# A change to a kernel

A Trainium2 kernel in Tile for eight cores. Each change is traced through the code before it is run; then its result is given, and at the end why.

## The inputs

From the reference program:

~~~python
D_MODEL = 1024
BATCH = 1
SEQ = 1024
DEPTH = 1
SSM_EXPAND = 2
SSM_D_INNER = SSM_EXPAND * D_MODEL
SSM_HEAD_DIM = 64
SSM_HEADS = SSM_D_INNER // SSM_HEAD_DIM
SSM_GROUPS = 4
SSM_HEADS_PER_GROUP = SSM_HEADS // SSM_GROUPS
SSM_D_STATE = 128
SSM_CONV = 4
SSM_CHUNK = 128
SSM_BC_DIM = SSM_GROUPS * SSM_D_STATE
SSM_CONV_DIM = SSM_D_INNER + 2 * SSM_BC_DIM
SSM_NORM_GROUP = SSM_D_INNER // SSM_GROUPS
SSM_DT_MIN = 0.001
SSM_DT_MAX = 0.1
LRU_WIDTH = 1280
LRU_BLOCKS = 10
LRU_BLOCK = LRU_WIDTH // LRU_BLOCKS
LRU_CONV = 4
LRU_C = 8.0
FFN_HIDDEN = -(-8 * D_MODEL // (3 * 256)) * 256
RMS_EPS = 1e-6
N_GATES = 2 * D_MODEL
IN_PROJ_DIM = N_GATES + SSM_D_INNER + SSM_CONV_DIM + SSM_HEADS + 2 * LRU_WIDTH
IN_SPLITS = (
    N_GATES,
    N_GATES + SSM_D_INNER,
    N_GATES + SSM_D_INNER + SSM_CONV_DIM,
    N_GATES + SSM_D_INNER + SSM_CONV_DIM + SSM_HEADS,
    N_GATES + SSM_D_INNER + SSM_CONV_DIM + SSM_HEADS + LRU_WIDTH,
)
~~~

The reference program's inputs, by name, type and shape, before any split over the cores:

~~~text
x: bfloat16 [1, 1024, 1024]
norm1_w: bfloat16 [1, 1024]
w_in: bfloat16 [1, 1024, 9760]
b_branch_gate: bfloat16 [1, 2048]
ssm_conv_w: bfloat16 [1, 4, 3072]
ssm_conv_b: bfloat16 [1, 3072]
ssm_dt_bias: bfloat16 [1, 32]
ssm_a_log: bfloat16 [1, 32]
ssm_d: bfloat16 [1, 32]
ssm_norm_w: bfloat16 [1, 2048]
w_out_ssm: bfloat16 [1, 2048, 1024]
lru_conv_w: bfloat16 [1, 4, 1280]
lru_conv_b: bfloat16 [1, 1280]
lru_w_r: bfloat16 [1, 10, 128, 128]
lru_b_r: bfloat16 [1, 1280]
lru_w_i: bfloat16 [1, 10, 128, 128]
lru_b_i: bfloat16 [1, 1280]
lru_lambda: bfloat16 [1, 1280]
w_out_lru: bfloat16 [1, 1280, 1024]
w_out: bfloat16 [1, 1024, 1024]
norm2_w: bfloat16 [1, 1024]
w_ffn_in: bfloat16 [1, 1024, 5632]
w_ffn_out: bfloat16 [1, 2816, 1024]
norm_f_w: bfloat16 [1024]
~~~

## The kernel

This version passes the check below. Lines that stand in the diff are not repeated here, as marked.

~~~python
from concourse import mybir
import concourse.bass as bass
from concourse.kernels.custom_comms.mesh import (
# ... lines 4 to 9 stand in the diff
BF = mybir.dt.bfloat16
F32 = mybir.dt.float32
EPS = 1e-6
GROUPS = [list(range(8))]
KB = 1024
def input_shard_spec():
    return {}
def kernel(tc, ins, outs):
    nc = tc.nc
    pid = nc.partition_id()
    with tc.sbuf_pool(name="cst", bufs=1) as cst_p, tc.sbuf_pool(name="mem", bufs=1) as mem, \
            tc.psum_pool(name="psb", bufs=3) as psb_p, tc.psum_pool(name="pss", bufs=2) as pss_p:
        with tc.manual_schedule(engines={ET.PE, ET.Activation, ET.DVE, ET.SP}):
            body(tc, nc, pid, ins, outs, cst_p, mem, psb_p, pss_p)
def body(tc, nc, pid, ins, outs, cst_p, mem, psb_p, pss_p):
    grp = pid // 2
    quad = pid // 4
    out = outs[0]
    V, S, G, T, SY = nc.vector, nc.scalar, nc.gpsimd, nc.tensor, nc.sync
    def big(name):
        return psb_p.tile([128, 1024], F32, name=name, tag="big")
    def sm(shape, dt, name):
        return pss_p.tile(shape, dt, name=name, tag="sm")
    def at(off_kb, shape, dt, name):
# ... lines 34 to 75 stand in the diff
    ident_f = cst([128, 128], F32, "ident_f")
    G.affine_select(out=ident_f[:], in_=ones_f[:], pattern=[[-1, 128]], compare_op=ALU.is_equal,
                    fill=0.0, base=0, channel_multiplier=1)
# ... lines 79 to 97 stand in the diff
    ni2 = cst([128, 32], BF, "ni2")
    V.tensor_scalar(ni2[:], i2[:], -1.0, None, op0=ALU.mult)
    ones = cst([128, 128], BF, "ones")
# ... lines 101 to 196 stand in the diff
    V.tensor_tensor(x1[:], pdt[:], dtb[:].unsqueeze(1).to_broadcast([128, 8, 4]), op=ALU.add)
    V.tensor_scalar(e1[:], x1[:], -1.0, None, op0=ALU.mult)
# ... lines 199 to 219 stand in the diff
    V.tensor_tensor(hl[:, 32:64], csb[:, 0, :], hl[:, 0:32], op=ALU.subtract)
    dec = cst([128, 32], F32, "dec")
    V.tensor_tensor(dec[:], csb[:, 1, :], csb[:, 0, :], op=ALU.subtract)
# ... lines 223 to 260 stand in the diff
    zs = at(162, [128, 2, 1024], BF, "zs")
    cbm = at(166, [128, 1024], BF, "cbm")
    bt = at(168, [128, 8, 128], BF, "bt")
# ... lines 264 to 295 stand in the diff
        pe = big("pe")
        for c in range(8):
            j = 4 * c + h
            sl = slice(128 * c, 128 * c + 128)
            T.matmul(pe[:, sl], i2[:, j:j + 1].to_broadcast([128, 128]), csr[:], start=True, stop=True)
        pl = big("pl")
        for c in range(8):
            j = 4 * c + h
            sl = slice(128 * c, 128 * c + 128)
            T.matmul(pl[:, sl], i2[:, j:j + 1].to_broadcast([128, 128]), csr[:], start=True, stop=False)
            T.matmul(pl[:, sl], csr[:], ni2[:, j:j + 1].to_broadcast([128, 128]), start=False, stop=False)
# ... lines 307 to 313 stand in the diff
        for c in range(4):
            for q in range(2):
                T.transpose(pxt[:, c, 128 * q:128 * q + 128], xs[:, q, 128 * (4 * g + c):128 * (4 * g + c) + 128], ident[:])
        pv = pxt[:].rearrange("p c (h e) -> p (c h) e", h=4)
        gs = slice(4 * g, 4 * g + 4)
        for dst, sc in ((xde, dtd), (xdt, dt)):
# ... lines 320 to 332 stand in the diff
            T.matmul(p_[:, 128 * c:128 * c + 128], bt[:, c, :], xde[:, c, 128 * q:128 * q + 128], start=True, stop=True)
        return p_
    def recur(q, p_):
        V.tensor_copy(st[:, 1, 128 * q:128 * q + 128], p_[:, 0:128])
        for c in range(1, 7):
            for hh in range(2):
                h = 2 * q + hh
# ... lines 340 to 354 stand in the diff
    rcvL = at(12, [128, 8, 2, 128], BF, "rcvL")
    sndG = at(16, [128, 8, 2, 128], BF, "sndG")
    rcvG = at(20, [128, 8, 2, 128], BF, "rcvG")
    def a2a(rcv, snd):
        tile_mesh_alltoall_device(tc, rcv[:].rearrange("p r a t -> p r (a t)"), snd[:].rearrange("p r a t -> p r (a t)"),
                                  replica_groups=GROUPS)
    def lru_gates(b):
        pg = []
        for m in range(2):
            p_ = big("pri")
            for hf in range(2):
                T.matmul(p_[:, 512 * hf:512 * hf + 512], wr[:, 2 * b + m, :], us[b][:, 512 * hf:512 * hf + 512], start=True, stop=True)
            pg.append(p_)
        thr = at(116, [128, 1024], F32, "thr%d" % b)
# ... lines 369 to 376 stand in the diff
    def lru_v(b, thi, tt, aa):
        v = at([128, 100][b], [128, 1024], F32, "v%d" % b)
        V.tensor_tensor(v[:], aa[:], aa[:], op=ALU.mult)
        V.scalar_tensor_tensor(v[:], v[:], 1.0, tt[:], op0=ALU.add, op1=ALU.mult)
        V.scalar_tensor_tensor(thi[:], thi[:], 1.0, us[b][:], op0=ALU.add, op1=ALU.mult)
        return v
    def ydiag(q):
        py = big("py")
        for c in range(8):
            sl = slice(128 * c, 128 * c + 128)
            for hh in range(2):
                h = 2 * q + hh
                T.matmul(py[64 * hh:64 * hh + 64, sl], xdt[:, c, 64 * h:64 * h + 64], Lh[h][:, sl],
                         start=True, stop=(c == 0))
            if c > 0:
                for hh in range(2):
                    h = 2 * q + hh
                    T.matmul(py[64 * hh:64 * hh + 64, sl], st[:, c, 64 * h:64 * h + 64], Eh[h][:, sl],
                             start=False, stop=True)
# ... lines 396 to 418 stand in the diff
        thi, tt, aa = g
        V.tensor_tensor(thi[:], thi[:], sq[:], op=ALU.mult)
# ... lines 421 to 432 stand in the diff
    wfo = ins["w_ffn_out"][0].rearrange("(k p) n -> p k n", p=128)
    slots = [154 + 4 * i for i in range(7)] + [116 + 4 * i for i in range(5)] + [76 + 4 * i for i in range(10)] + \
        [56 + 4 * i for i in range(5)] + [24 + 4 * i for i in range(8)]
    fw, fo = [], []
    n = 0
    for j in range(11):
        a = at(slots[n], [128, 8, 256], BF, "fwg%d" % j)
        SY.dma_start(out=a[:], in_=wfi[:, :, 256 * j:256 * j + 256])
        b = at(slots[n + 1], [128, 8, 256], BF, "fwu%d" % j)
        SY.dma_start(out=b[:], in_=wfi[:, :, 2816 + 256 * j:2816 + 256 * j + 256])
        c = at(slots[n + 2], [128, 2, 1024], BF, "fwo%d" % j)
        SY.dma_start(out=c[:], in_=wfo[:, 2 * j:2 * j + 2, :])
# ... lines 445 to 464 stand in the diff
    ossm = big("ossm")
    for t in range(8):
        for k in range(16):
            T.matmul(ossm[:, 128 * t:128 * t + 128], ws[:, k, 128 * t:128 * t + 128], yw[:, k, :], start=(k == 0), stop=(k == 15))
    t2 = at(194, [128, 8, 128], BF, "t2")
    V.scalar_tensor_tensor(t2[:], rcvG[:, :, 0, :], 1.0, ossm[:].rearrange("p (t k) -> p t k", t=8), op0=ALU.add, op1=ALU.mult)
    olru = big("olru")
    lr_src = [(i, 0) for i in range(8)] + [(0, 1), (4, 1)]
    for t in range(8):
        for k in range(10):
            rr, aa = lr_src[k]
            T.matmul(olru[:, 128 * t:128 * t + 128], wl[:, k, 128 * t:128 * t + 128], rcvL[:, rr, aa, :], start=(k == 0), stop=(k == 9))
    t1 = at(8, [128, 8, 128], BF, "t1")
    ph = big("ph")
    for hf in range(2):
        ts_ = slice(4 * hf, 4 * hf + 4)
        V.scalar_tensor_tensor(t1[:, ts_, :], rcvG[:, ts_, 1, :], 1.0, olru[:, 512 * hf:512 * hf + 512].rearrange("p (t k) -> p t k", t=4),
                               op0=ALU.add, op1=ALU.mult)
        V.tensor_tensor(t2[:, ts_, :], t2[:, ts_, :], t1[:, ts_, :], op=ALU.add)
    for k in range(8):
        for hf in range(2):
            T.matmul(ph[:, 512 * hf:512 * hf + 512], t2[:, k, :], wo[:, k, 512 * hf:512 * hf + 512], start=(k == 0), stop=(k == 7))
    h1 = at(0, [128, 1024], F32, "h1")
    hn = at(8, [128, 1024], BF, "hn")
    hnT = at(10, [128, 8, 128], BF, "hnT")
    h2 = at(16, [128, 1024], F32, "h2")
    ob = at(22, [128, 1024], BF, "ob")
    def rms(src, junk, name):
        s_ = cst([128, 2], F32, name + "s")
        for hf in range(2):
            S.activation(junk[:, 512 * hf:512 * hf + 512], src[:, 512 * hf:512 * hf + 512], AF.Square, accum_out=s_[:, hf:hf + 1])
        m_ = cst([128, 1], F32, name + "m")
        V.tensor_tensor(m_[:], s_[:, 0:1], s_[:, 1:2], op=ALU.add)
        V.tensor_scalar(m_[:], m_[:], 1.0 / 1024, EPS, op0=ALU.mult, op1=ALU.add)
        r_ = cst([128, 1], F32, name + "r")
        G.tensor_tensor(r_[:], m_[:], nhalf[:, 0:1], op=ALU.pow)
        return r_
    for hf in range(2):
        hs = slice(512 * hf, 512 * hf + 512)
        V.scalar_tensor_tensor(h1[:, hs], ph[:, hs], 0.5, xown[:, hs], op0=ALU.mult, op1=ALU.add)
    r2 = rms(h1, hn, "n2")
    V.tensor_scalar(hn[:], h1[:], r2[:], None, op0=ALU.mult)
    pT = sm([128, 8, 128], BF, "pT2")
    for k in range(8):
        T.transpose(pT[:, k, :], hn[:, 128 * k:128 * k + 128], ident[:])
    V.tensor_tensor(hnT[:], pT[:], scol[:, 16:24].unsqueeze(2).to_broadcast([128, 8, 128]), op=ALU.mult)
    po = big("po")
    acts = [None] * 11
    def ffn_in(j):
        pf = sm([128, 4, 128], F32, "pf")
        for m in range(4):
            wt = fw[j][m // 2]
            for k in range(8):
                T.matmul(pf[:, m, :], wt[:, k, 128 * (m % 2):128 * (m % 2) + 128], hnT[:, k, :], start=(k == 0), stop=(k == 7))
        sg = at(20 + 0.5 * (j % 2), [128, 2, 128], BF, "sg")
        S.activation(sg[:], pf[:, 0:2, :], AF.Silu)
        ac = at(21 + 0.5 * (j % 2), [128, 2, 128], BF, "ac")
        V.tensor_tensor(ac[:], sg[:], pf[:, 2:4, :], op=ALU.mult)
        acts[j] = ac
    def ffn_out(j):
        for m in range(2):
            for hf in range(2):
                T.matmul(po[:, 512 * hf:512 * hf + 512], acts[j][:, m, :], fo[j][:, m, 512 * hf:512 * hf + 512],
                         start=(j == 0 and m == 0), stop=(j == 10 and m == 1))
    ffn_in(0)
    for j in range(1, 11):
        ffn_in(j)
        ffn_out(j - 1)
    ffn_out(10)
    for hf in range(2):
        hs = slice(512 * hf, 512 * hf + 512)
        V.tensor_tensor(h2[:, hs], po[:, hs], h1[:, hs], op=ALU.add)
# ... lines 537 to 541 stand in the diff
~~~

## The check

Each version is built for the chip and then run in the instruction-level simulator with its race detector on. The run must end, and the outputs must be finite and agree with the reference within bounds. A version can fail by a data race, a semaphore race, a deadlock, NaN or inf, wrong values, a read of memory that it has not written, or a refusal by the build. The simulator fills memory that was never written with NaN and refuses most reads of bytes that still belong to an earlier tile. Tile gives a tile its slot at its first write; tiles of one tag take their slots in the order in which the code first writes them, while other ready work may be reordered; a deadlock over slots is found when the kernel is built.

## Change 1, to the kernel above

~~~diff
--- before.py
+++ after.py
@@ -4,6 +4,8 @@
     tile_mesh_allgather_device,
     tile_mesh_alltoall_device,
 )
+from concourse.libnrt import PhysicalAddress, logical_to_physical_core_id
+from concourse.replica_groups import get_dma_mask_from_physical
 AF = mybir.ActivationFunctionType
 ALU = mybir.AluOpType
 ET = mybir.EngineType
@@ -34,42 +36,25 @@
         return mem.tile(shape, dt, name=name, offset=int(off_kb * KB))
     def cst(shape, dt, name):
         return cst_p.tile(shape, dt, name=name)
+    xown = cst([128, 1024], BF, "xown")
+    SY.dma_start(out=xown[:], in_=ins["x"][0, bass.ds(pid * 128, 128), :])
     srow = cst([32, 128], BF, "srow")
     SY.dma_start(out=srow[24:32, :], in_=ins["norm1_w"][0].rearrange("(r c) -> r c", c=128))
-    x = ins["x"][0].rearrange("(t p) d -> t p d", p=128)
-    xi = []
-    for i in range(8):
-        t = at(116 + 2 * i, [128, 1024], BF, "xi%d" % i)
-        SY.dma_start(out=t[:], in_=x[i])
-        xi.append(t)
     wv = ins["w_in"][0].rearrange("(k p) n -> p k n", p=128)
     wdt = cst([128, 8, 4], BF, "wdt")
-    def load_w(kb, off, n, name):
-        w = at(kb, [128, 8, n], BF, name)
+    def load_w(w, off, n):
         SY.dma_start(out=w[:], in_=wv[:, :, bass.ds(off, n)])
-        return w
     lx_o = [pid * 128, quad * 128 + 1024]
-    wB = load_w(92, grp * 128 + 6144, 128, "wB")
+    wB = at(92, [128, 8, 128], BF, "wB")
+    wC = at(94, [128, 8, 128], BF, "wC")
+    wX = at(96, [128, 8, 256], BF, "wX")
+    wZ = at(100, [128, 8, 256], BF, "wZ")
+    wLX = [at(104 + 2 * b, [128, 8, 128], BF, "wLX%d" % b) for b in range(2)]
+    wLY = [at(108 + 2 * b, [128, 8, 128], BF, "wLY%d" % b) for b in range(2)]
+    wG = [at(112 + 2 * b, [128, 8, 128], BF, "wG%d" % b) for b in range(2)]
+    load_w(wB, grp * 128 + 6144, 128)
     SY.dma_start(out=wdt[:], in_=wv[:, :, bass.ds(pid * 4 + 7168, 4)])
-    wC = load_w(94, grp * 128 + 6656, 128, "wC")
-    wX = load_w(96, pid * 256 + 4096, 256, "wX")
-    wZ = load_w(100, pid * 256 + 2048, 256, "wZ")
-    wLX = [load_w(104 + 2 * b, lx_o[b] + 7200, 128, "wLX%d" % b) for b in range(2)]
-    wr = cst([128, 4, 128], BF, "wr")
-    for b in range(2):
-        row = pid if b == 0 else quad + 8
-        for m, nm in enumerate(("lru_w_r", "lru_w_i")):
-            SY.dma_start(out=wr[:, 2 * b + m, :], in_=ins[nm][0, bass.ds(row, 1)].rearrange("h i j -> i (h j)"))
-    wLY = [load_w(108 + 2 * b, lx_o[b] + 8480, 128, "wLY%d" % b) for b in range(2)]
-    wG = [load_w(112 + 2 * b, pid * 128 + 1024 * b, 128, "wG%d" % b) for b in range(2)]
-    ws = at(24, [128, 16, 1024], BF, "ws")
-    wl = at(56, [128, 10, 1024], BF, "wl")
-    wsv = ins["w_out_ssm"][0].rearrange("(k p) n -> p k n", p=128)
-    for i in range(2):
-        SY.dma_start(out=ws[:, 8 * i:8 * i + 8], in_=wsv[:, 8 * i:8 * i + 8])
-    xown = cst([128, 1024], BF, "xown")
-    SY.dma_start(out=xown[:], in_=ins["x"][0, bass.ds(pid * 128, 128), :])
-    SY.dma_start(out=wl[:], in_=ins["w_out_lru"][0].rearrange("(k p) n -> p k n", p=128))
+    load_w(wC, grp * 128 + 6656, 128)
     S.preload_act_table_set("natural_log_exp_and_others")
     ones_f = cst([128, 128], F32, "ones_f")
     V.memset(ones_f[:], 1.0)
@@ -79,19 +64,94 @@
     tri_f = cst([128, 128], F32, "tri_f")
     G.affine_select(out=tri_f[:], in_=ones_f[:], pattern=[[1, 128]], compare_op=ALU.is_ge,
                     fill=0.0, base=0, channel_multiplier=-1)
+    prow = cst([128, 128], BF, "prow")
+    V.memset(prow[:], 0.0)
     eps_c = cst([128, 1], F32, "eps_c")
     V.memset(eps_c[:], EPS)
     nhalf = cst([128, 4], F32, "nhalf")
     V.memset(nhalf[:], -0.5)
-    prow = cst([64, 128], BF, "prow")
-    V.memset(prow[:], 0.0)
+    ident = cst([128, 128], BF, "ident")
+    V.tensor_copy(ident[:], ident_f[:])
+    cw, cb = ins["ssm_conv_w"][0], ins["ssm_conv_b"]
+    lw = ins["lru_conv_w"][0]
+    for q in range(2):
+        S.dma_start(out=prow[4 * q:4 * q + 4, :], in_=cw[:, bass.ds(pid * 256 + 128 * q, 128)])
+    for q in range(2):
+        S.dma_start(out=prow[8 + 4 * q:12 + 4 * q, :], in_=cw[:, bass.ds(grp * 128 + 2048 + 512 * q, 128)])
+    hs = at(116, [128, 8, 128], BF, "hs")
+    jk = at(118, [128, 1024], BF, "jk")
+    ss = cst([128, 2], F32, "ss")
+    rs = cst([128, 1], F32, "rs")
+    S.activation(jk[:, 0:512], xown[:, 0:512], AF.Square, accum_out=ss[:, 0:1])
+    V.scalar_tensor_tensor(jk[:, 512:1024], xown[:, 512:1024], 1.0, xown[:, 512:1024], op0=ALU.mult, op1=ALU.mult,
+                           accum_out=ss[:, 1:2])
+    V.tensor_tensor(rs[:], ss[:, 0:1], ss[:, 1:2], op=ALU.add)
+    S.activation(rs[:], rs[:], AF.Ln, scale=1.0 / 1024, bias=eps_c[:])
+    S.activation(rs[:], rs[:], AF.Exp, scale=-0.5)
+    pt2 = sm([128, 32], BF, "pt2")
+    T.transpose(pt2[:], srow[:], ident[0:32, 0:32])
+    scol = cst([128, 32], F32, "scol")
+    V.tensor_copy(scol[:, 24:32], pt2[:, 24:32])
+    xn = at(120, [128, 1024], BF, "xn")
+    for hf in range(2):
+        V.tensor_scalar(xn[:, 512 * hf:512 * hf + 512], xown[:, 512 * hf:512 * hf + 512], rs[:], None, op0=ALU.mult)
+    hT = [at(76 + 8 * i, [128, 8, 4, 128], BF, "hT%d" % i) for i in range(2)]
+    for i in range(2):
+        pT = sm([128, 4, 128], BF, "pT")
+        for kk in range(4):
+            k = 4 * i + kk
+            T.transpose(pT[:, kk, :], xn[:, 128 * k:128 * k + 128], ident[:])
+        V.tensor_tensor(hs[:, 4 * i:4 * i + 4, :], pT[:], scol[:, 24 + 4 * i:28 + 4 * i].unsqueeze(2).to_broadcast([128, 4, 128]),
+                        op=ALU.mult)
+        tile_mesh_allgather_device(tc, hT[i][:].rearrange("p r k t -> p r (k t)"), hs[:, 4 * i:4 * i + 4, :].rearrange("p k t -> p (k t)"),
+                                   "R p f -> S p R f", replica_groups=GROUPS)
+    dtb = cst([128, 4], BF, "dtb")
+    alog = cst([128, 4], BF, "alog")
+    G.dma_start(out=dtb[:], in_=ins["ssm_dt_bias"][0, bass.ds(pid * 4, 4)].partition_broadcast(128))
+    G.dma_start(out=alog[:], in_=ins["ssm_a_log"][0, bass.ds(pid * 4, 4)].partition_broadcast(128))
+    for q in range(2):
+        S.dma_start(out=prow[16 + q:17 + q, :], in_=cb[:, bass.ds(pid * 256 + 128 * q, 128)])
+        S.dma_start(out=prow[18 + q:19 + q, :], in_=cb[:, bass.ds(grp * 128 + 2048 + 512 * q, 128)])
+    for i, nm in enumerate(("lru_conv_b", "lru_b_r", "lru_b_i", "lru_lambda")):
+        G.dma_start(out=prow[32 + 10 * i:42 + 10 * i, :], in_=ins[nm][0].rearrange("(r c) -> r c", c=128))
+    for k in range(4):
+        G.dma_start(out=prow[72 + 10 * k:82 + 10 * k, :], in_=lw[k].rearrange("(r c) -> r c", c=128))
+    for i in range(2):
+        G.dma_start(out=prow[20 + i:21 + i, :], in_=ins["b_branch_gate"][:, bass.ds(pid * 128 + 1024 * i, 128)])
+    dsk = cst([128, 2], BF, "dsk")
+    for q in range(2):
+        for hh in range(2):
+            G.dma_start(out=dsk[64 * hh:64 * hh + 64, q:q + 1],
+                        in_=ins["ssm_d"][0, bass.ds(pid * 4 + 2 * q + hh, 1)].partition_broadcast(64))
+    G.dma_start(out=srow[0:16, :], in_=ins["ssm_norm_w"][0].rearrange("(r c) -> r c", c=128))
+    G.dma_start(out=srow[16:24, :], in_=ins["norm2_w"][0].rearrange("(r c) -> r c", c=128))
+    nf_b = cst([128, 1024], BF, "nf_b")
+    G.dma_start(out=nf_b[:], in_=ins["norm_f_w"][:].partition_broadcast(128))
+    V.tensor_copy(wX[:, 0, 0:1], hT[0][:, 0, 0, 0:1])
+    load_w(wX, pid * 256 + 4096, 256)
+    load_w(wZ, pid * 256 + 2048, 256)
+    for b in range(2):
+        load_w(wLX[b], lx_o[b] + 7200, 128)
+    wr = cst([128, 4, 128], BF, "wr")
+    for b in range(2):
+        row = pid if b == 0 else quad + 8
+        for m, nm in enumerate(("lru_w_r", "lru_w_i")):
+            SY.dma_start(out=wr[:, 2 * b + m, :], in_=ins[nm][0, bass.ds(row, 1)].rearrange("h i j -> i (h j)"))
+    for b in range(2):
+        load_w(wLY[b], lx_o[b] + 8480, 128)
+    for b in range(2):
+        load_w(wG[b], pid * 128 + 1024 * b, 128)
+    ws = at(24, [128, 16, 1024], BF, "ws")
+    wl = at(56, [128, 10, 1024], BF, "wl")
+    wsv = ins["w_out_ssm"][0].rearrange("(k p) n -> p k n", p=128)
+    for i in range(2):
+        SY.dma_start(out=ws[:, 8 * i:8 * i + 8], in_=wsv[:, 8 * i:8 * i + 8])
+    SY.dma_start(out=wl[:], in_=ins["w_out_lru"][0].rearrange("(k p) n -> p k n", p=128))
     hl = cst([128, 128], BF, "hl")
     V.memset(hl[:], 0.0)
     ub = [at(182 + 2.0625 * i, [128, 1028], BF, "ub%d" % i) for i in range(2)]
     for u in ub:
         V.memset(u[:, 0:4], 0.0)
-    ident = cst([128, 128], BF, "ident")
-    V.tensor_copy(ident[:], ident_f[:])
     i2 = cst([128, 32], BF, "i2")
     V.memset(i2[:], 0.0)
     V.tensor_tensor(i2[0:64, :], ident_f[0:64, 0:32], ident_f[0:64, 32:64], op=ALU.add)
@@ -101,96 +161,31 @@
     V.tensor_copy(ones[:], ones_f[:])
     negmask = cst([128, 128], BF, "negmask")
     V.tensor_scalar(negmask[:], tri_f[:], 1.0, 1e30, op0=ALU.subtract, op1=ALU.mult)
-    pcol = cst([128, 64], F32, "pcol")
-    scol = cst([128, 32], F32, "scol")
-    G.dma_start(out=srow[0:16, :], in_=ins["ssm_norm_w"][0].rearrange("(r c) -> r c", c=128))
-    G.dma_start(out=srow[16:24, :], in_=ins["norm2_w"][0].rearrange("(r c) -> r c", c=128))
-    dtb = cst([128, 4], BF, "dtb")
-    alog = cst([128, 4], BF, "alog")
-    G.dma_start(out=dtb[:], in_=ins["ssm_dt_bias"][0, bass.ds(pid * 4, 4)].partition_broadcast(128))
-    G.dma_start(out=alog[:], in_=ins["ssm_a_log"][0, bass.ds(pid * 4, 4)].partition_broadcast(128))
-    cw, cb = ins["ssm_conv_w"], ins["ssm_conv_b"]
-    lw = ins["lru_conv_w"]
-    xs_o = [pid * 256, pid * 256 + 128, grp * 128 + 2048, grp * 128 + 2560]
-    for i in (2, 3, 0, 1):
-        G.dma_start(out=prow[4 * i:4 * i + 4, :], in_=cw[0, :, bass.ds(xs_o[i], 128)])
-        G.dma_start(out=prow[24 + i:25 + i, :], in_=cb[:, bass.ds(xs_o[i], 128)])
-    for i in range(2):
-        G.dma_start(out=prow[16 + 4 * i:20 + 4 * i, :], in_=lw[0, :, bass.ds(lx_o[i], 128)])
-    r = 28
-    for nm in ("lru_conv_b", "lru_b_r", "lru_b_i", "lru_lambda"):
-        for i in range(2):
-            G.dma_start(out=prow[r:r + 1, :], in_=ins[nm][:, bass.ds(lx_o[i], 128)])
-            r += 1
-    for i in range(2):
-        G.dma_start(out=prow[r:r + 1, :], in_=ins["b_branch_gate"][:, bass.ds(pid * 128 + 1024 * i, 128)])
-        r += 1
-    dsk = cst([128, 2], BF, "dsk")
-    for q in range(2):
-        for hh in range(2):
-            G.dma_start(out=dsk[64 * hh:64 * hh + 64, q:q + 1],
-                        in_=ins["ssm_d"][0, bass.ds(pid * 4 + 2 * q + hh, 1)].partition_broadcast(64))
-    nf_b = cst([128, 1024], BF, "nf_b")
-    G.dma_start(out=nf_b[:], in_=ins["norm_f_w"][:].partition_broadcast(128))
-    pt2 = sm([128, 32], BF, "pt2")
-    T.transpose(pt2[:], srow[:], ident[0:32, 0:32])
-    V.tensor_copy(scol[:], pt2[:])
-    hT = at(76, [128, 8, 1024], BF, "hT")
-    ss = cst([128, 8], F32, "ss")
-    rs = cst([128, 8], F32, "rs")
-    jk = [at(132 + 2 * i, [128, 1024], BF, "jk%d" % i) for i in range(2)]
-    def xstats(i):
-        if i % 2 == 0:
-            S.activation(jk[0][:], xi[i][:], AF.Square, accum_out=ss[:, i:i + 1])
-        else:
-            V.scalar_tensor_tensor(jk[1][:], xi[i][:], 1.0, xi[i][:], op0=ALU.mult, op1=ALU.mult, accum_out=ss[:, i:i + 1])
-    def xscale(g):
-        gs = slice(4 * g, 4 * g + 4)
-        S.activation(rs[:, gs], ss[:, gs], AF.Ln, scale=1.0 / 1024, bias=eps_c[:])
-        S.activation(rs[:, gs], rs[:, gs], AF.Exp, scale=-0.5)
-        for i in range(4 * g, 4 * g + 4):
-            V.tensor_scalar(xi[i][:], xi[i][:], rs[:, i:i + 1], None, op0=ALU.mult)
-    def xtrans(g):
-        for k2 in range(4):
-            pT = sm([128, 2, 512], BF, "pT")
-            for kk in range(2):
-                k = 2 * k2 + kk
-                for i in range(4):
-                    T.transpose(pT[:, kk, 128 * i:128 * i + 128], xi[4 * g + i][:, 128 * k:128 * k + 128], ident[:])
-            k = 2 * k2
-            V.tensor_scalar(hT[:, k, 512 * g:512 * g + 512], pT[:, 0, :], scol[:, 24 + k:25 + k], None, op0=ALU.mult)
-            S.mul(hT[:, k + 1, 512 * g:512 * g + 512], pT[:, 1, :], scol[:, 25 + k:26 + k])
     def proj_half(ps, w, j, hf):
+        o = ps[:, 512 * hf:512 * hf + 512].rearrange("p (r t) -> p r t", r=4)
         for k in range(8):
-            T.matmul(ps[:, 512 * hf:512 * hf + 512], w[:, k, 128 * j:128 * j + 128],
-                     hT[:, k, 512 * hf:512 * hf + 512], start=(k == 0), stop=(k == 7))
+            T.matmul(o, w[:, k, 128 * j:128 * j + 128], hT[k // 4][:, 4 * hf:4 * hf + 4, k % 4, :], start=(k == 0), stop=(k == 7))
     def proj(w, j, name):
         ps = big(name)
-        proj_half(ps, w, j, 0)
-        proj_half(ps, w, j, 1)
+        for i in range(2):
+            for hf in range(2):
+                o = ps[:, 512 * hf:512 * hf + 512].rearrange("p (r t) -> p r t", r=4)
+                for k in range(4 * i, 4 * i + 4):
+                    T.matmul(o, w[:, k, 128 * j:128 * j + 128], hT[i][:, 4 * hf:4 * hf + 4, k % 4, :], start=(k == 0), stop=(k == 7))
         return ps
-    for i in range(4):
-        xstats(i)
-    xscale(0)
-    xstats(4)
-    xstats(5)
-    xtrans(0)
-    xstats(6)
-    xstats(7)
-    xscale(1)
-    pB = big("pB")
-    proj_half(pB, wB, 0, 0)
-    xtrans(1)
-    pt = sm([128, 64], BF, "pt")
-    T.transpose(pt[:], prow[:], ident[0:64, 0:64])
-    V.tensor_copy(pcol[:], pt[:])
-    aexp = cst([128, 4], F32, "aexp")
-    S.activation(aexp[:], alog[:], AF.Exp)
+    pB = proj(wB, 0, "pB")
     pdt = sm([128, 8, 4], F32, "pdt")
     for c in range(8):
         for k in range(8):
-            T.matmul(pdt[:, c, :], hT[:, k, 128 * c:128 * c + 128], wdt[:, k, :], start=(k == 0), stop=(k == 7))
-    proj_half(pB, wB, 0, 1)
+            T.matmul(pdt[:, c, :], hT[k // 4][:, c, k % 4, :], wdt[:, k, :], start=(k == 0), stop=(k == 7))
+    aexp = cst([128, 4], F32, "aexp")
+    S.activation(aexp[:], alog[:], AF.Exp)
+    pC = big("pC")
+    proj_half(pC, wC, 0, 0)
+    pt = sm([128, 128], BF, "pt")
+    T.transpose(pt[:], prow[:], ident[:])
+    pcol = cst([128, 128], F32, "pcol")
+    lcol = cst([128, 2, 8], F32, "lcol")
     dt = cst([128, 8, 4], F32, "dt")
     x1 = cst([128, 8, 4], F32, "x1")
     e1 = cst([128, 8, 4], F32, "e1")
@@ -199,21 +194,24 @@
     V.tensor_tensor(e1[:], e1[:], x1[:], op=ALU.min)
     S.activation(e1[:], e1[:], AF.Exp)
     S.activation(e1[:], e1[:], AF.Ln, bias=1.0)
+    V.tensor_copy(pcol[:], pt[:])
+    pl_ = pcol[:, 32:112].rearrange("p (i b) -> p i b", b=10)
+    for b in range(2):
+        V.tensor_copy(lcol[:, b, :].unsqueeze(2), pl_[:, :, bass.ds(pid if b == 0 else quad + 8, 1)])
     nl = cst([128, 2], F32, "nl")
-    V.tensor_scalar(nl[:], pcol[:, 34:36], -1.0, None, op0=ALU.mult)
+    V.tensor_scalar(nl[:], lcol[:, :, 3], -1.0, None, op0=ALU.mult)
     nab = cst([128, 2], F32, "nab")
-    V.tensor_tensor(nab[:], nl[:], pcol[:, 34:36], op=ALU.min)
+    V.tensor_tensor(nab[:], nl[:], lcol[:, :, 3], op=ALU.min)
+    V.scalar_tensor_tensor(dt[:], x1[:], 0.0, e1[:], op0=ALU.max, op1=ALU.add)
     S.activation(nab[:], nab[:], AF.Exp)
     S.activation(nab[:], nab[:], AF.Ln, bias=1.0)
-    V.scalar_tensor_tensor(dt[:], x1[:], 0.0, e1[:], op0=ALU.max, op1=ALU.add)
     dA = cst([128, 8, 4], F32, "dA")
     V.scalar_tensor_tensor(dA[:], dt[:], -1.0, aexp[:].unsqueeze(1).to_broadcast([128, 8, 4]), op0=ALU.mult, op1=ALU.mult)
     pcs = sm([128, 2, 32], F32, "pcs")
     dA2 = dA[:].rearrange("p c h -> p (c h)")
+    proj_half(pC, wC, 0, 1)
     T.matmul(pcs[:, 0, :], tri_f[:], dA2, start=True, stop=True)
     T.matmul(pcs[:, 1, :], ones_f[:], dA2, start=True, stop=True)
-    pC = big("pC")
-    proj_half(pC, wC, 0, 0)
     csb = cst([128, 2, 32], F32, "csb")
     V.tensor_copy(csb[:], pcs[:])
     V.tensor_copy(hl[:, 0:32], csb[:, 0, :])
@@ -223,38 +221,47 @@
     S.activation(dec[:], dec[:], AF.Exp)
     cd = cst([128, 8, 4], F32, "cd")
     S.activation(cd[:].rearrange("p c h -> p (c h)"), csb[:, 1, :], AF.Exp)
-    pr = sm([128, 128], BF, "pr")
-    T.transpose(pr[:], hl[:], ident[:])
-    proj_half(pC, wC, 0, 1)
+    S.preload_act_table_set("silu_and_others")
+    def late_params():
+        V.tensor_copy(scol[:, 0:24], pt3[:, 0:24])
+        V.scalar_tensor_tensor(ch[:], nl[:], 0.0, nab[:], op0=ALU.max, op1=ALU.add)
+        V.tensor_scalar(ch[:], ch[:], 4.0, None, op0=ALU.mult)
+        V.tensor_scalar(nch[:], ch[:], -1.0, None, op0=ALU.mult)
+        V.tensor_scalar(hb[:], lcol[:, :, 1:3], 0.5, None, op0=ALU.mult)
+        V.tensor_scalar(hg[:], pcol[:, 20:22], 0.5, None, op0=ALU.mult)
+        V.tensor_copy(dsk_f[:], dsk[:])
+    dtd = cst([128, 8, 4], F32, "dtd")
+    ch = cst([128, 2], F32, "ch")
+    nch = cst([128, 2], F32, "nch")
+    hb = cst([128, 2, 2], F32, "hb")
+    hg = cst([128, 2], F32, "hg")
+    dsk_f = cst([128, 2], F32, "dsk_f")
     csr = cst([128, 128], BF, "csr")
-    V.tensor_copy(csr[:], pr[:])
-    dtd = cst([128, 8, 4], F32, "dtd")
-    V.tensor_tensor(dtd[:], dt[:], dec[:].rearrange("p (c h) -> p c h", h=4), op=ALU.mult)
-    ch = cst([128, 2], F32, "ch")
-    V.scalar_tensor_tensor(ch[:], nl[:], 0.0, nab[:], op0=ALU.max, op1=ALU.add)
-    V.tensor_scalar(ch[:], ch[:], 4.0, None, op0=ALU.mult)
-    nch = cst([128, 2], F32, "nch")
-    V.tensor_scalar(nch[:], ch[:], -1.0, None, op0=ALU.mult)
-    hb = cst([128, 4], F32, "hb")
-    V.tensor_scalar(hb[:], pcol[:, 30:34], 0.5, None, op0=ALU.mult)
-    hg = cst([128, 2], F32, "hg")
-    V.tensor_scalar(hg[:], pcol[:, 36:38], 0.5, None, op0=ALU.mult)
-    dsk_f = cst([128, 2], F32, "dsk_f")
-    V.tensor_copy(dsk_f[:], dsk[:])
     cnt = [0]
-    def evict(ps):
-        u = ub[cnt[0] % 2]
+    accs = [at(186.25 + 2 * i, [128, 1024], BF, "acc%d" % i) for i in range(2)]
+    pp = [at(122 + 2 * i, [128, 1024], BF, "pp%d" % i) for i in range(3)]
+    def evict(ps, w3, bc):
+        n_ = cnt[0] % 2
         cnt[0] += 1
-        S.copy(u[:, 4:1028], ps[:])
-        return u
-    accs = [at(186.25 + 2 * i, [128, 1024], BF, "acc%d" % i) for i in range(2)]
-    def conv(u, wc, bc, dst):
-        acc = accs[cnt[0] % 2]
-        V.tensor_scalar(acc[:], u[:, 4:1028], pcol[:, wc + 3:wc + 4], pcol[:, bc:bc + 1], op0=ALU.mult, op1=ALU.add)
-        for t in (2, 1, 0):
-            o = dst if (t == 0 and dst is not None) else acc[:]
-            V.scalar_tensor_tensor(o, u[:, t + 1:t + 1025], pcol[:, wc + t:wc + t + 1], acc[:], op0=ALU.mult, op1=ALU.add)
+        S.copy(ub[n_][:, 4:1028], ps[:])
+        S.activation(accs[n_][:], ps[:], AF.Identity, scale=w3, bias=bc)
+        return ub[n_], accs[n_]
+    def conv(ua, wcol, dst):
+        u, acc = ua
+        for t in range(3):
+            V.tensor_scalar(pp[t][:], u[:, t + 1:t + 1025], wcol(t), None, op0=ALU.mult)
+        V.tensor_tensor(pp[0][:], pp[0][:], pp[1][:], op=ALU.add)
+        V.tensor_tensor(acc[:], acc[:], pp[2][:], op=ALU.add)
+        V.tensor_tensor(acc[:] if dst is None else dst, pp[0][:], acc[:], op=ALU.add)
         return acc
+    def scol_(i):
+        return lambda t: pcol[:, 4 * i + t:4 * i + t + 1]
+    def lcol_(b):
+        return lambda t: lcol[:, b, 4 + t:5 + t]
+    def evict_s(ps, i):
+        return evict(ps, pcol[:, 4 * i + 3:4 * i + 4], pcol[:, 16 + (i if i < 2 else i):17 + i])
+    def evict_l(ps, b):
+        return evict(ps, lcol[:, b, 7:8], lcol[:, b, 0:1])
     Bs = at(154, [128, 1024], BF, "Bs")
     Cs = at(156, [128, 1024], BF, "Cs")
     xs = at(158, [128, 2, 1024], BF, "xs")
@@ -264,32 +271,40 @@
     xdt = at(170, [128, 8, 256], BF, "xdt")
     xde = at(174, [128, 8, 256], BF, "xde")
     st = at(178, [128, 8, 256], BF, "st")
-    u = evict(pB)
-    a = conv(u, 8, 26, None)
-    u = evict(pC)
+    uB = evict_s(pB, 2)
+    uC = evict_s(pC, 3)
+    a = conv(uB, scol_(2), None)
+    S.activation(Bs[:], a[:], AF.Silu)
     pX0 = proj(wX, 0, "pX0")
-    S.activation(Bs[:], a[:], AF.Silu)
-    a = conv(u, 12, 27, None)
-    u = evict(pX0)
+    pr = sm([128, 128], BF, "pr")
+    T.transpose(pr[:], hl[:], ident[:])
+    pt3 = sm([128, 32], BF, "pt3")
+    T.transpose(pt3[:], srow[:], ident[0:32, 0:32])
+    V.tensor_copy(csr[:], pr[:])
+    V.tensor_tensor(dtd[:], dt[:], dec[:].rearrange("p (c h) -> p c h", h=4), op=ALU.mult)
+    a = conv(uC, scol_(3), None)
+    uX0 = evict_s(pX0, 0)
+    S.activation(Cs[:], a[:], AF.Silu)
     pX1 = proj(wX, 1, "pX1")
-    S.activation(Cs[:], a[:], AF.Silu)
-    a = conv(u, 0, 24, None)
-    u = evict(pX1)
+    late_params()
+    a = conv(uX0, scol_(0), None)
+    uX1 = evict_s(pX1, 1)
+    S.activation(xs[:, 0, :], a[:], AF.Silu)
     pZ0 = proj(wZ, 0, "pZ0")
+    a = conv(uX1, scol_(1), None)
     S.activation(zs[:, 0, :], pZ0[:], AF.Silu)
-    S.activation(xs[:, 0, :], a[:], AF.Silu)
-    a = conv(u, 4, 25, None)
+    S.activation(xs[:, 1, :], a[:], AF.Silu)
     pcb = big("pcb")
     pbt = sm([128, 8, 128], BF, "pbt")
     for c in range(8):
         sl = slice(128 * c, 128 * c + 128)
         T.matmul(pcb[:, sl], Bs[:, sl], Cs[:, sl], start=True, stop=True)
         T.transpose(pbt[:, c, :], Bs[:, sl], ident[:])
-    S.copy(bt[:], pbt[:])
+    V.tensor_copy(bt[:], pbt[:])
     pZ1 = proj(wZ, 1, "pZ1")
-    S.activation(xs[:, 1, :], a[:], AF.Silu)
+    S.copy(cbm[:], pcb[:])
     S.activation(zs[:, 1, :], pZ1[:], AF.Silu)
-    S.copy(cbm[:], pcb[:])
+    S.preload_act_table_set("exp_and_others")
     Eh = [at(138 + 2 * h, [128, 1024], BF, "E%d" % h) for h in range(4)]
     Lh = [at(146 + 2 * h, [128, 1024], BF, "L%d" % h) for h in range(4)]
     def decay_mm(h):
@@ -307,7 +322,7 @@
             T.matmul(pl[:, sl], ident[:], negmask[:], start=False, stop=True)
         S.activation(Eh[h][:], pe[:], AF.Exp)
         S.activation(Lh[h][:], pl[:], AF.Exp)
-        V.tensor_tensor(Eh[h][:], Eh[h][:], Cs[:], op=ALU.mult)
+        G.tensor_tensor(Eh[h][:], Eh[h][:], Cs[:], op=ALU.mult)
         V.tensor_tensor(Lh[h][:], Lh[h][:], cbm[:], op=ALU.mult)
     def xt(g):
         pxt = sm([128, 4, 256], BF, "pxt")
@@ -320,13 +335,6 @@
             V.tensor_tensor(dst[:, gs, :].rearrange("p c (h e) -> p (c h) e", h=4), pv,
                             sc[:, gs, :].rearrange("p c h -> p (c h)").unsqueeze(2).to_broadcast([128, 16, 64]), op=ALU.mult)
     us = [at(190.25 + 2 * b, [128, 1024], BF, "lu%d" % b) for b in range(2)]
-    xt(0)
-    decay_mm(0)
-    xt(1)
-    decay_mm(1)
-    pL0 = proj(wLX[0], 0, "pL0")
-    u0 = evict(pL0)
-    pst = []
     def states(q):
         p_ = big("pst")
         for c in range(7):
@@ -340,15 +348,21 @@
                 o = 64 * h
                 V.scalar_tensor_tensor(st[:, c + 1, o:o + 64], st[:, c, o:o + 64], cd[:, c, h:h + 1],
                                        p_[:, 128 * c + 64 * hh:128 * c + 64 * hh + 64], op0=ALU.mult, op1=ALU.add)
+    decay_mm(0)
+    xt(0)
+    xt(1)
+    decay_mm(1)
+    ps0 = states(0)
+    recur(0, ps0)
+    pL0 = proj(wLX[0], 0, "pL0")
+    uL0 = evict_l(pL0, 0)
     decay_mm(2)
-    ps0 = states(0)
-    conv(u0, 16, 28, us[0][:])
-    decay_mm(3)
-    recur(0, ps0)
-    pL1 = proj(wLX[1], 0, "pL1")
-    u1 = evict(pL1)
     ps1 = states(1)
     recur(1, ps1)
+    conv(uL0, lcol_(0), us[0][:])
+    decay_mm(3)
+    pL1 = proj(wLX[1], 0, "pL1")
+    uL1 = evict_l(pL1, 1)
     sndS = at(0, [128, 8, 2, 128], BF, "sndS")
     rcvS = at(4, [128, 8, 2, 128], BF, "rcvS")
     sndL = at(8, [128, 8, 2, 128], BF, "sndL")
@@ -369,8 +383,8 @@
         thi = at([120, 92][b], [128, 1024], BF, "thi%d" % b)
         tt = at([122, 94][b], [128, 1024], BF, "tt%d" % b)
         aa = at([124, 96][b], [128, 1024], F32, "at%d" % b)
-        S.activation(thr[:], pg[0][:], AF.Tanh, scale=0.5, bias=hb[:, b:b + 1])
-        S.activation(thi[:], pg[1][:], AF.Tanh, scale=0.5, bias=hb[:, 2 + b:3 + b])
+        S.activation(thr[:], pg[0][:], AF.Tanh, scale=0.5, bias=hb[:, b, 0:1])
+        S.activation(thi[:], pg[1][:], AF.Tanh, scale=0.5, bias=hb[:, b, 1:2])
         S.activation(tt[:], thr[:], AF.Tanh, scale=ch[:, b:b + 1], bias=ch[:, b:b + 1])
         S.activation(aa[:], thr[:], AF.Exp, scale=nch[:, b:b + 1], bias=nch[:, b:b + 1])
         return thi, tt, aa
@@ -396,23 +410,22 @@
         V.scalar_tensor_tensor(xs[:, q, :], xs[:, q, :], dsk_f[:, q:q + 1], py[:], op0=ALU.mult, op1=ALU.add)
         V.tensor_tensor(sndS[:, :, q, :], xs[:, q, :].rearrange("p (s t) -> p s t", s=8),
                         zs[:, q, :].rearrange("p (s t) -> p s t", s=8), op=ALU.mult)
-    g0 = lru_gates(0)
     ydiag(0)
-    pLY0 = proj(wLY[0], 0, "pLY0")
     ydiag(1)
     a2a(rcvS, sndS)
-    conv(u1, 20, 29, us[1][:])
+    g0 = lru_gates(0)
+    conv(uL1, lcol_(1), us[1][:])
     v0 = lru_v(0, *g0)
+    pLY0 = proj(wLY[0], 0, "pLY0")
     g1 = lru_gates(1)
+    v1 = lru_v(1, *g1)
     sq0 = at(132, [128, 1024], BF, "sq0")
     S.activation(sq0[:], v0[:], AF.Sqrt, scale=0.25)
-    pG0 = proj(wG[0], 0, "pG0")
-    v1 = lru_v(1, *g1)
     sq1 = at(104, [128, 1024], BF, "sq1")
     S.activation(sq1[:], v1[:], AF.Sqrt, scale=0.25)
+    pLY1 = proj(wLY[1], 0, "pLY1")
     ge0 = at(134, [128, 1024], BF, "ge0")
     S.activation(ge0[:], pLY0[:], AF.Gelu_apprx_tanh)
-    pLY1 = proj(wLY[1], 0, "pLY1")
     ge1 = at(136, [128, 1024], BF, "ge1")
     S.activation(ge1[:], pLY1[:], AF.Gelu_apprx_tanh)
     for b, (g, sq, ge) in enumerate(((g0, sq0, ge0), (g1, sq1, ge1))):
@@ -421,12 +434,27 @@
         V.tensor_tensor_scan(tt[:], aa[:], thi[:], 0.0, op0=ALU.mult, op1=ALU.add)
         V.tensor_tensor(sndL[:, :, b, :], tt[:].rearrange("p (s t) -> p s t", s=8),
                         ge[:].rearrange("p (s t) -> p s t", s=8), op=ALU.mult)
+        if b == 0:
+            sqr = at(182, [128, 4, 4, 128], BF, "sqr")
+            rv = rcvS[:].rearrange("p (g r) a t -> p g (r a) t", g=4)
+            V.tensor_tensor(sqr[:], rv, rv, op=ALU.mult)
     a2a(rcvL, sndL)
+    pG0 = proj(wG[0], 0, "pG0")
     S.activation(sndG[:, :, 0, :], pG0[:].rearrange("p (s t) -> p s t", s=8), AF.Tanh, scale=0.5, bias=hg[:, 0:1])
+    yw = at(186, [128, 16, 128], BF, "yw")
+    G.tensor_tensor(yw[:], rcvS[:].rearrange("p r a t -> p (r a) t"),
+                    scol[:, 0:16].unsqueeze(2).to_broadcast([128, 16, 128]), op=ALU.mult)
+    pssq = sm([128, 4, 128], F32, "pssq")
+    for kk in range(4):
+        T.matmul(pssq[:], ones[:], sqr[:, :, kk, :], start=(kk == 0), stop=(kk == 3))
+    rg = at(190, [128, 4, 128], F32, "rg")
+    V.tensor_scalar(rg[:], pssq[:], 1.0 / 512, EPS, op0=ALU.mult, op1=ALU.add)
+    rgb = at(192, [128, 4, 128], BF, "rgb")
+    G.tensor_tensor(rgb[:], rg[:], nhalf[:].unsqueeze(2).to_broadcast([128, 4, 128]), op=ALU.pow)
     pG1 = proj(wG[1], 0, "pG1")
     S.activation(sndG[:, :, 1, :], pG1[:].rearrange("p (s t) -> p s t", s=8), AF.Tanh, scale=0.5, bias=hg[:, 1:2])
     a2a(rcvG, sndG)
-    S.preload_act_table_set("natural_log_exp_and_others")
+    S.preload_act_table_set("silu_and_others")
     wo = at(138, [128, 8, 1024], BF, "wo")
     SY.dma_start(out=wo[:], in_=ins["w_out"][0].rearrange("(k p) n -> p k n", p=128))
     wfi = ins["w_ffn_in"][0].rearrange("(k p) n -> p k n", p=128)
@@ -445,20 +473,6 @@
         fw.append((a, b))
         fo.append(c)
         n += 3
-    sqr = at(182, [128, 4, 4, 128], BF, "sqr")
-    rv = rcvS[:].rearrange("p (g r) a t -> p g (r a) t", g=4)
-    V.tensor_tensor(sqr[:], rv, rv, op=ALU.mult)
-    pssq = sm([128, 4, 128], F32, "pssq")
-    for kk in range(4):
-        T.matmul(pssq[:], ones[:], sqr[:, :, kk, :], start=(kk == 0), stop=(kk == 3))
-    rg = at(190, [128, 4, 128], F32, "rg")
-    S.activation(rg[:], pssq[:], AF.Ln, scale=1.0 / 512, bias=eps_c[:])
-    rgb = at(192, [128, 4, 128], BF, "rgb")
-    S.activation(rgb[:], rg[:], AF.Exp, scale=-0.5)
-    S.preload_act_table_set("silu_and_others")
-    yw = at(186, [128, 16, 128], BF, "yw")
-    V.tensor_tensor(yw[:], rcvS[:].rearrange("p r a t -> p (r a) t"),
-                    scol[:, 0:16].unsqueeze(2).to_broadcast([128, 16, 128]), op=ALU.mult)
     for g in range(4):
         V.tensor_tensor(yw[:, 4 * g:4 * g + 4, :], yw[:, 4 * g:4 * g + 4, :],
                         rgb[:, g:g + 1, :].to_broadcast([128, 4, 128]), op=ALU.mult)
@@ -537,5 +551,20 @@
     r3 = rms(h2, hn, "n3")
     V.scalar_tensor_tensor(ob[:], h2[:], r3[:], nf_b[:], op0=ALU.mult, op1=ALU.mult)
     oall = at(138, [128, 8, 1024], BF, "oall")
-    tile_mesh_allgather_device(tc, oall[:], ob[:], "R p f -> S p R f", replica_groups=GROUPS)
-    SY.dma_start(out=out[0].rearrange("(r p) d -> p r d", p=128), in_=oall[:])
+    G.memset(oall[:], 0.0)
+    with tc.collective(replica_groups=GROUPS, shared_outs=[oall[:]], sems=1) as cc:
+        (recv,) = cc.sems
+        for arm in tc.SwitchCoreId([ET.Pool], n=128):
+            me = arm.logical % 8
+            node = arm.node_id_4
+            phys = [logical_to_physical_core_id(arm.logical - me + r, node) for r in range(8)]
+            root = PhysicalAddress.from_phys(phys[0], node_id=node)
+            if me == 0:
+                total = sum(bin(get_dma_mask_from_physical(phys[r], phys[0])).count("1") for r in range(1, 8))
+                cc.wait_entry_barrier(synchronizes=[])
+                cc.wait_inc(recv, total, acquire=[oall[:]])
+            else:
+                cc.remote_dma(oall[:, me, :], ob[:], remote_sem=recv, pid=root.pnc, routing_id=root.rid,
+                              dma_engine_mask=get_dma_mask_from_physical(phys[me], phys[0]))
+    SY.dma_start(out=out[0, 0:128, :], in_=ob[:])
+    SY.dma_start(out=out[0, 128:1024, :].rearrange("(r p) d -> p r d", p=128), in_=oall[:, 1:8, :])
~~~

### Trace

1. Hunks in order.
   - Imports: address and mask helpers.
   - Load head: `xown` is loaded first, the eight `xi` tiles go, and weight tiles are allocated before their loads.
   - Setup: `prow` grows to [128, 128]. Each core now normalises 128 rows, and two allgathers fill `hT[0]` and `hT[1]`. `srow` is transposed twice, into `pt2` and `pt3`.
   - Parameters: `lcol` is selected by core id, and `hb` becomes [128, 2, 2].
   - Convolution: `pp` tiles at 122, 124 and 126; `evict` writes `ub` and `accs`.
   - Middle: heads, states and gates are reordered, and `Eh` is multiplied on Pool.
   - Tail: `sqr`, `yw`, `rg` and `rgb` move earlier.
   - End: the allgather becomes a gather into core 0, with `oall` memset.

2. Does every row that the first transpose reads have a writer? The tile is `srow = cst([32, 128], BF, "srow")`. The only write before the transpose is `SY.dma_start(out=srow[24:32, :], ...norm1_w...)`, which covers rows 24 to 31.
   - Then comes `T.transpose(pt2[:], srow[:], ident[0:32, 0:32])`, which reads rows 0 to 31.
   - The writes to `srow[0:16, :]` and `srow[16:24, :]` now stand after the allgather loop. The old code issued both before its `pt2` transpose.
   - No memset of `srow` is printed; `prow` has one and `srow` does not. The kernel lines between these hunks are printed and hold none.
   - The later DMAs cannot supply the bytes. In program order they follow the read, so the dependency between them is write-after-read.
   - So 24 of 32 partitions, 256 bytes each, are read before any write, on every schedule.

3. Does the narrow copy close that? `V.tensor_copy(scol[:, 24:32], pt2[:, 24:32])` takes only the columns from written rows. If the transpose moves data only, the NaN stays in `pt2[:, 0:24]`, which nothing reads. If it is evaluated as a product with the identity, each output sums over 32 rows, and NaN times 0 spoils all columns. The Trainium skill's TensorE page describes the transpose as a matmul in transpose mode with identity as the other operand; it does not say how an unused NaN row behaves. The copy limits which results are used, not which bytes the PE reads. The read of unwritten memory stands.

4. Is `prow` treated alike? It is memset whole, then rows 0 to 21 and 32 to 111 are filled. The `pt` transpose comes after those DMAs in the code, so rows 22 to 31 and 112 to 127 read as zero. Indexing: `pcol[:, 32:112]` viewed as (i b) with b = 10 gives i = 0 bias, 1 and 2 gate biases, 3 lambda, 4 to 7 taps. `lcol[:, b, 4 + t]`, `lcol[:, b, 7:8]` and `lcol[:, :, 1:3]` agree. The `pt3` transpose follows both late `srow` DMAs, so its 32 rows are written.

5. Is the new `hT` layout consistent? Each tile is 8 × 4 × 128 × 2 = 8 KiB, at 76 to 84 and 84 to 92. For k = 0, `hT[0][:, 4*hf:4*hf+4, 0, :]` is 4 × 128 = 512 columns; for k = 5 it is `hT[1]`, slot 1; for k = 7, slot 3. The output view is [128, 4, 128] in one 2 KiB bank. `proj` closes each half's group across both i; halves lie in different banks, so one start does not clear the other's bits.

6. Do `pp` and the gate tiles collide? `pp` covers 122 to 128; `tt0` is 122 to 124 and `aa0` is 124 to 128. `lru_gates(0)` stands before `conv(uL1, lcol_(1), us[1][:])`, which writes `pp` again. Since a tile gets its slot at its first write, `tt0` on ACT must wait for `pp`'s release, after that convolution on DVE. The convolution needs `uL1`, evicted on ACT ahead of the gates, and no result of `g0`; `lru_v(0, *g0)` comes later on DVE. The waits run one way, so no cycle arises.

7. Do the eviction buffers survive? The ACT order is evict B (n 0), evict C (n 1), Silu into `Bs`, evict X0 (n 0), Silu into `Cs`, evict X1 (n 1). Each reuse follows the Silu that read the same `acc`. L0 and L1 take n 0 and n 1.

8. PSUM: `big` has three slots of two banks and `sm` two of one, eight banks in all. pB, pC and pX0 fill three; pX1 follows B's eviction. At the gates, pri, pri and pLY0 hold three, and the second pri pair takes slots freed by the Tanh reads. pLY1 follows one of those; pLY0 is freed by `ge0`, whose inputs do not need a further `big` tile before pLY1.

9. Tail tiles: `sqr` 182 to 186 follows `ub`; `yw` 186 to 190 follows `accs`; `rg` and `rgb` at 190 to 193 follow `us`. The last uses of `ub`, `accs` and `us` are in `conv(uL0...)`, `conv(uL1...)` or `lru_v`, ahead in DVE order. Pool reads `rg` from SBUF, and `pssq` is read by DVE, so the Trainium skill's bar on Pool in PSUM is kept. `Eh` times `Cs` on Pool is also SBUF only.

10. Constant space: the named `cst` tiles come to about 10.7 KB by hand (`xown` 2048, `nf_b` 2048, `wr` 1024, three 512-byte masks, `pcol` 512, the rest small). `mem` ends at 196 KiB with `t2`, which leaves about 12,288 of the 208 KiB. It fits, with about 230 bytes of growth.

11. Output: core 0 waits for the count of mask bits from cores 1 to 7, then stores `oall[:, 1:8, :]` behind its own `ob` in rows 0 to 127. Those rows are right on core 0. Other cores store their own `ob` in rows 0 to 127 and zeros below, which is wrong if every core's output is compared; the printed text does not say. The body of `cc.wait_entry_barrier(synchronizes=[])` is not printed either, so its ordering against `G.memset(oall[:], 0.0)` stays open.

12. Weighing: the earliest fault is the `pt2` transpose, certain on every schedule and ahead of any collective. Its 24 unwritten rows should be met as a read of never-written memory, with NaN in `pt2` the alternative reading of the same event. The partial copy leaves some chance that the simulator lets it through. The core-0 gather is a lesser, later doubt. The forecast is a failure by an unwritten read.

Verdict before the run: it reads memory that it has not written, or goes out of bounds (chance of passing: 38 in 100).

### Result

The version passed the check.

## Why change 1 passed

A near version read memory that it had not written, or went out of bounds:

~~~text
concourse.bass_interp.WorkerFailure: Worker process crashed during simulation: 2 (exit code 1), 5 (exit code 1), 8 (exit code 1)
Worker 2 raised RuntimeError: Attempt to read data for sbuf tensor oall_1850 (id: 184) accessed memory that's potentially conflicting with
- wo_1055 (line 36, id: 115)
(The other workers' errors are in this exception's `raised`, and on stderr.)
~~~

From that version to this one:

~~~diff
--- before.py
+++ after.py
@@ -552,4 +552,5 @@
     V.scalar_tensor_tensor(ob[:], h2[:], r3[:], nf_b[:], op0=ALU.mult, op1=ALU.mult)
     oall = at(138, [128, 8, 1024], BF, "oall")
+    G.memset(oall[:], 0.0)
     with tc.collective(replica_groups=GROUPS, shared_outs=[oall[:]], sems=1) as cc:
         (recv,) = cc.sems
~~~

The riskiest place is the tail. `wo = at(138, [128, 8, 1024], BF, "wo")` and `oall = at(138, [128, 8, 1024], BF, "oall")` both cover 138 to 154 KiB. Every core runs `SY.dma_start(out=out[0, 128:1024, :]...in_=oall[:, 1:8, :])`, but only core 0 receives remote rows. The other arms send `ob` and write nothing locally.

The rule comes from the check as printed: a tile takes its slot at its first write, and most reads of bytes that still belong to an earlier tile are refused. `G.memset(oall[:], 0.0)` is that first write, on every core. The near version differs by that line alone, and worker 2's message names the pair: `oall_1850` conflicting with `wo_1055`. Which core worker 2 is, the message does not say; likely a sender.

On core 0, `cc.wait_inc(recv, total, acquire=[oall[:]])` holds no engine; it makes later accesses of `oall`, hence the store, wait for the count. What orders the remote writes behind the memset is not printed; the race detector reported nothing.

The early `srow` read is harmless here. Rows 0 to 23 belong to no earlier tile; this transpose reads them as NaN, and `V.tensor_copy(scol[:, 24:32], pt2[:, 24:32])` takes only columns from written rows. The run shows that the NaN did not spread.

On a chip. No chip run of this version is shown, and a pass in the simulator leaves that open.

The trace in hindsight. Steps 2 and 3 hold as far as they go: the rows are read unwritten, and the narrow copy does not change which bytes the PE reads. Step 12 and the verdict went wrong by taking that read for a failure; the simulator fills such memory with NaN, and this transpose of it passed. Step 3 left the transpose's arithmetic open, so the trace never settled whether the NaN could reach a result. The Trainium skill's PSUM page says a transpose writes the input dtype uncast and that a 2-byte one overwrites, which favours moved data. The passing version has this early read.

Step 11 saw zeros on the other cores but never compared the two offsets of 138, so it missed what the memset protects. Its "core 0 waits for the count" is loose: the declaration binds later accesses of `oall` and holds no engine. Its doubt about other cores' outputs did not fail the check.

Without padding, step 10's growth is 268 bytes, not about 230: `pcol` adds 256 and `lcol` 64, while `ss` and `rs` lose 24 and 28. Step 9 omits that `yw` at 186 also meets the tail of the second `ub`, and `rg` the tail of the second `acc`.

To carry over. When an allgather becomes a gather to one core, check that every core which still reads rows of the receive tile that it does not receive writes them locally first or drops the read, above all when its offset reuses another tile's bytes. For a partly written tile that a PE transpose reads, follow the unwritten part to a consumer before calling it a failure.
